# A change to a kernel

A Trainium2 kernel in raw Bass. Each change is traced through the code before it is run; then its result is given, and at the end why.

## The inputs

From the reference program:

~~~python
D_MODEL = 1024
BATCH = 1
SEQ = 256
DEPTH = 2
GRID_W = 64
CTX_LEN = 256
MLA_HEADS = 8
QK_NOPE = 64
QK_ROPE = 32
V_DIM = 64
Q_LORA = 256
KV_LORA = 128
Q_BLOCK = 128
ROPE_BASE = 10000.0
ATTN_SCALE = (QK_NOPE + QK_ROPE) ** -0.5
ATTN_W = MLA_HEADS * V_DIM
POOL_WINDOWS = (2, 4, 8, 16)
POOL_GROUPS = 4
POOL_W = D_MODEL // 2
POOL_GC = POOL_W // POOL_GROUPS
IN_W = Q_LORA + KV_LORA + QK_ROPE + POOL_W
IN_SPLITS = (Q_LORA, Q_LORA + KV_LORA, Q_LORA + KV_LORA + QK_ROPE)
MIX_W = ATTN_W + POOL_W
FNET_GROUPS = 4
FNET_GC = D_MODEL // FNET_GROUPS
D_FF_DENSE = 2816
N_EXPERTS = 8
TOP_K = 2
D_FF_EXPERT = 3584
N_EVEN = (DEPTH + 1) // 2
N_ODD = DEPTH // 2
EPS = 1e-6
kernel_name = "hybrid_mla_pool_fnet_moe_prefix_dit"
_drawn_inputs = setup_inputs
def setup_inputs(seed: int = 0) -> dict:
    key = jax.random.key(seed)
    ks = iter(jax.random.split(key, 32))
    D = D_MODEL
    HQ = MLA_HEADS * (QK_NOPE + QK_ROPE)
    HKV = MLA_HEADS * (QK_NOPE + V_DIM)
    def nrm(shape, scale):
        return jax.random.normal(next(ks), shape, jnp.float32) * scale
    return {
        "x": nrm((BATCH, SEQ, D), 1.0),
        "c": nrm((BATCH, D), 1.0),
        "ctx": nrm((BATCH, CTX_LEN, D), 1.0),
        "c_ctx": nrm((D,), 1.0),
        "ada_w": nrm((DEPTH, D, 6 * D), 0.5 * D ** -0.5),
        "ada_b": nrm((DEPTH, 6 * D), 0.02),
        "norm_mix_g": 1.0 + nrm((DEPTH, D), 0.02),
        "norm_ffn_g": 1.0 + nrm((DEPTH, D), 0.02),
        "mix_in_w": nrm((N_EVEN, D, IN_W), D ** -0.5),
        "cq_norm_g": 1.0 + nrm((N_EVEN, Q_LORA), 0.02),
        "ckv_norm_g": 1.0 + nrm((N_EVEN, KV_LORA), 0.02),
        "w_uq": nrm((N_EVEN, Q_LORA, HQ), Q_LORA ** -0.5),
        "w_ukv": nrm((N_EVEN, KV_LORA, HKV), KV_LORA ** -0.5),
        "pool_w": nrm((N_EVEN, POOL_GROUPS, POOL_GC, POOL_GC), POOL_GC ** -0.5),
        "pool_scale": 1.0 + nrm((N_EVEN, POOL_W), 0.02),
        "mix_out_w": nrm((N_EVEN, MIX_W, D), MIX_W ** -0.5),
        "ffn_w1": nrm((N_EVEN, D, D_FF_DENSE), D ** -0.5),
        "ffn_w3": nrm((N_EVEN, D, D_FF_DENSE), D ** -0.5),
        "ffn_w2": nrm((N_EVEN, D_FF_DENSE, D), D_FF_DENSE ** -0.5),
        "fnet_out_w": nrm((N_ODD, D, D), D ** -0.5),
        "router_w": nrm((N_ODD, D, N_EXPERTS), D ** -0.5),
        "moe_w1": nrm((N_ODD, N_EXPERTS, D, D_FF_EXPERT), D ** -0.5),
        "moe_w3": nrm((N_ODD, N_EXPERTS, D, D_FF_EXPERT), D ** -0.5),
        "moe_w2": nrm((N_ODD, N_EXPERTS, D_FF_EXPERT, D), D_FF_EXPERT ** -0.5),
        "final_g": 1.0 + nrm((D,), 0.02),
    }
def setup_inputs(seed=0):
    import zlib
    import numpy as np
    out = dict(_drawn_inputs(seed))
    spreads = {}
    factors = {'ctx': 4.238,
     'norm_mix_g': 6.921,
     'norm_ffn_g': 4.216,
     'cq_norm_g': 8.0,
     'ckv_norm_g': 8.0,
     'pool_scale': 6.458,
     'final_g': 2.851}
    for name, (base, spread) in spreads.items():
        noise = np.random.default_rng([zlib.crc32(name.encode()), seed]).standard_normal(out[name].shape)
        drawn = base * np.exp(spread * noise) if base else spread * noise
        out[name] = __import__('jax').numpy.asarray(drawn.astype(out[name].dtype))
    for name, factor in factors.items():
        out[name] = (out[name] * factor).astype(out[name].dtype)
    return out
~~~

## The kernel

This version passes the check below. Parts that the changes do not touch are left out, as marked.

~~~python
import math
from contextlib import ExitStack
import numpy as np
import concourse.bass as bass
from concourse import mybir
F32 = mybir.dt.float32
F32R = mybir.dt.float32r
I32 = mybir.dt.int32
ALU = mybir.AluOpType
ACT = mybir.ActivationFunctionType
AX_X = mybir.AxisListType.X
P = 128
D = 1024
KD = D // P
T = 256
# ... lines 16 to 18 left out
HEADS, NOPE, ROPE, VD = 8, 64, 32, 64
QK = NOPE + ROPE
Q_LORA, KV_LORA = 256, 128
WINDOWS = (2, 4, 8, 16)
NG = 4
GC = D // NG
F_DENSE, F_EXPERT, EXPERTS = 2816, 3584, 8
PAIR = 2 * P
GROUPS = F_DENSE // PAIR
# ... lines 28 to 31 left out
CAP = 96
MAX_ROUNDS = -(-T // CAP)
TABLE = EXPERTS * (MAX_ROUNDS + 1)
UNIT = KD * 512
UNIT_SLOTS = 3
PIECE = 2048
PIECE_SLOTS = 14
RING = PIECE_SLOTS * PIECE
SCRATCH = UNIT_SLOTS * UNIT
ADA_UNITS = 6 * D // 512
# ... lines 42 to 47 stand in the diff
_at = 0
for _name, _n in (("mix_g", 16), ("ffn_g", 16), ("final_g", 8), ("cq_g", 2), ("ckv_g", 1), ("pool_scale", 4),
                  ("ada_b", 96), ("cond", 16)):
# ... lines 51 to 55 left out
for _name, _n in (("ident", P), ("mean", P), ("before", P), ("rot", QK), ("iota8", 2 * EXPERTS),
                  ("iota", CAP), ("edge", NG * 2 * PAD), ("eps", 1)):
# ... lines 58 to 60 left out
def dense_pieces():
    order = []
    for g in range(GROUPS):
        order += [("w1", g), ("w3", g)] + ([("w2", g - 1)] if g else [])
    return order + [("w2", GROUPS - 1)]
# ... lines 66 to 70 left out
DENSE = dense_pieces()
EXPERT = expert_pieces()
PIECES = len(EXPERT)
DENSE_UNITS = -(-len(DENSE) // 2)
ADA_DENSE = {0: (0, 1), 2: (2,), 4: (3,)}
def constants():
# ... lines 77 to 112 left out
    dft = np.concatenate([chan, row], axis=1).astype(np.float32)
    return con, rope, dft
def build(nc, vec_d, con_d, rope_d, x_d, ctx_d, ada_d, mixa_d, mixb_d, attn_d, mixout_d, ffn_d,
          dft_d, fnet_d, router_d, moe_d, out_d):
    ctx = ExitStack()
    with ctx:
        def sb(name, cols, dt=F32):
            return ctx.enter_context(nc.sbuf_tensor(name, [P, cols], dt))
        def sem(name):
            return ctx.enter_context(nc.semaphore(name))
        ring = sb("ring", RING)
        split = sb("split", 6 * PIECE + 2 * KD * CAP + 2 * 4 * CAP, F32R)
# ... lines 125 to 134 left out
        bank = [ctx.enter_context(nc.psum_tensor(f"bank{b}", [P, 512], F32)) for b in range(8)]
        def view(t, at, *dims):
            n = int(np.prod(dims))
            v = t[:, at:at + n]
            if len(dims) == 2:
                return v.rearrange("p (a b) -> p a b", a=dims[0])
            if len(dims) == 3:
                return v.rearrange("p (a b c) -> p a b c", a=dims[0], b=dims[1])
            return v
# ... lines 144 to 149 left out
        scratch = SCRATCH
        square = view(ring, scratch, KD, TA)
        keys = view(ring, scratch, HEADS, TA)
        h_all = view(ring, scratch + 4096, KD, TA)
        values = view(ring, scratch + 4096, 4, HEADS * VD)
        probs = view(ring, scratch + 6144, 4, TA)
        ctxT = view(ring, scratch + 8192, KD, TC)
        queries = view(ring, scratch + 8192, HEADS, T)
        lora_sq = view(ring, scratch + 10240, 2, 512)
        rope_tmp = view(ring, scratch + 10240, 512)
        probsT = view(ring, scratch + 10240, 2, 4, T)
        mixed = view(ring, scratch + 12288, KD, T)
        pool0 = view(ring, scratch + 12288, NG, PADDED)
        cqT = view(ring, scratch + 14336, 2, T)
        ckvT = view(ring, scratch + 14848, TA)
        krT = view(ring, scratch + 15360, TA)
        ada_rows = view(ring, scratch + 15872, 512)
        square_l = view(ring, scratch, KD, T)
# ... lines 168 to 175 stand in the diff
        pool_w = view(work, 2560, NG, P)
        pool1 = view(work, 3072, NG, PADDED)
        pool2 = view(work, 3072 + NG * PADDED, NG, PADDED)
# ... lines 179 to 189 left out
        gate_at = view(work, 4800, 2, TABLE)
        assert TABLE == 32 and 3072 + 2 * NG * PADDED == 5248
        high_d = view(split, 0, SPLITS_DENSE, PIECE)
# ... lines 193 to 200 stand in the diff
            return ap.bitcast(F32)
        vec_in, con_in, x_in, ctx_in = sem("vec_in"), sem("con_in"), sem("x_in"), sem("ctx_in")
        attn_in, rope_in, router_in = sem("attn_in"), sem("rope_in"), sem("router_in")
        unit_in = [sem(f"unit_in{i}") for i in range(UNIT_SLOTS)]
        unit_free = [sem(f"unit_free{i}") for i in range(UNIT_SLOTS)]
        piece_in = [sem(f"piece_in{i}") for i in range(PIECE_SLOTS)]
        scratch_free = sem("scratch_free")
        cond_ready = sem("cond_ready")
        rows_ready, rows_taken, ada_ready, ada_taken = (
            sem("rows_ready"), sem("rows_taken"), sem("ada_ready"), sem("ada_taken"))
        rows_zero = sem("rows_zero")
        h_high, h_low = sem("h_high"), sem("h_low")
        squared, mean_ready, root_ready = sem("squared"), sem("mean_ready"), sem("root_ready")
# ... lines 214 to 225 left out
        pv_ready, pv_taken = sem("pv_ready"), sem("pv_taken")
        pool_ready, pool_taken = sem("pool_ready"), sem("pool_taken")
        proj_ready, residual = sem("proj_ready"), sem("residual")
# ... lines 229 to 236 stand in the diff
            sem("gap_ready"), sem("odds_ready"), sem("mask_ready"), sem("rank_ready"), sem("loops_ready"))
        pick_ready, gathered, x_high, x_low = sem("pick_ready"), sem("gathered"), sem("x_high"), sem("x_low")
        e_high, e_low, e_used = sem("e_high"), sem("e_low"), sem("e_used")
# ... lines 240 to 248 left out
        units, first_unit = [], {}
        def add(name, src, cols):
            first_unit.setdefault(name, len(units))
            units.append((src, cols))
        def add_ada(part):
            for u in range(4):
                add(f"ada{part}_{u}", ada_d[part // PARTS, 4 * (part % PARTS) + u], UNIT)
        for part in range(1):
            add_ada(part)
        add("mixa", mixa_d, KD * 512)
        add("mixb", mixb_d, KD * 416)
        for part in (1, 2, 3):
            add_ada(part)
        for n in range(2):
            add("mixout", mixout_d[n], KD * 512)
        for n in range(DENSE_UNITS):
            m = min(2, len(DENSE) - 2 * n)
            if n in ADA_DENSE:
                for u in ADA_DENSE[n]:
                    add(f"ada4_{u}", ada_d[1, 4 + u], UNIT)
            add(f"ffn{n}", ffn_d[n][:, 0:m * PIECE], m * PIECE)
        for u in range(2):
            add(f"ada5_{u}", ada_d[1, 8 + u], UNIT)
        add("dft", dft_d, 4 * 512)
        for n in range(2):
            add("fnet", fnet_d[n], KD * 512)
        for u in range(2, 4):
            add(f"ada5_{u}", ada_d[1, 8 + u], UNIT)
        unit_uses = [len(range(s, len(units), UNIT_SLOTS)) for s in range(UNIT_SLOTS)]
        def unit_slot(n):
            return n % UNIT_SLOTS
        def unit_wait(eng, n):
            eng.wait_ge(unit_in[unit_slot(n)], 16 * (n // UNIT_SLOTS + 1))
        def rows_of(run):
            return rstd[:, T:TA] if run == 6 else ada_rows[:, 0:P * len(RUNS[run][1])]
        def piece_view(n):
# ... lines 285 to 293 stand in the diff
        RUNS = [(part, (0, 1, 2, 3), 6, 7) for part in range(4)] + [(4, (0, 1, 2, 3), 2, 3), (5, (0, 1), 0, 1), (5, (2, 3), 7, 7)]
        RUN_OF = {(part, u): n for n, (part, us, _, _) in enumerate(RUNS) for u in us}
        PREP = [("kr", 0)] + [("q", p) for p in range(4)] + [(kind, p) for p in range(4) for kind in ("rot", "k")] \
            + [("v", p) for p in range(4)]
        PREP_BY = ["act" if kind in ("q", "k", "v") else "dve" for kind, _ in PREP]
# ... lines 299 to 309 left out
        def _(sp):
            def unit_load(n):
                src, cols = units[n]
                s = unit_slot(n)
# ... lines 314 to 319 stand in the diff
            sp.dma_start(ctxT, ctx_d).then_inc(ctx_in, 16)
            for n in range(first_unit["mixb"] + 1):
                unit_load(n)
# ... lines 323 to 358 stand in the diff
            rounds = sp.value_load(loops[0:1, 1:2], min_val=1, max_val=MAX_ROUNDS)
            with sp.If(rounds > 1):
                with sp.Fori(1, rounds) as r:
                    with sp.Fori(0, EXPERTS) as e:
                        expert_loads(e, EXPERTS * r + e)
            sp.wait_ge(out_ready, KD)
            sp.dma_start(out_d, view(ring, 0, KD * T)).then_inc(stored, 16)
            sp.wait_ge(stored, 16)
        @block.gpsimd
        def _(pool):
# ... lines 369 to 386 left out
            for g, w in enumerate(WINDOWS):
                at = (pool1 if g % 2 == 0 else pool2)[:, g, PAD - w // 2:PAD - w // 2 + T]
# ... lines 389 to 392 left out
                nc.gpsimd.tensor_tensor(at, at, pool0[:, g, PAD:PAD + T], ALU.subtract).then_inc(pooled, 1)
        @block.scalar
        def _(act):
# ... lines 396 to 403 left out
            def root(stage, source):
                act.wait_ge(mean_ready, stage + 1)
                nc.scalar.activation(rstd[:, 0:source.shape[-1]], source, ACT.Sqrt, bias=C("eps")).then_inc(root_ready, 1)
# ... lines 407 to 412 left out
            def adac(layer, part, k, who=0):
                at = 96 * layer + 2 * (KD * part + k) + who
# ... lines 415 to 422 left out
            for n in range(2):
                act.wait_ge(mixa_ready, n + 1)
                nc.scalar.activation(pool0[:, 2 * n:2 * n + 2, PAD:PAD + T],
                                     bank[1 + n][:, :].rearrange("p (a b) -> p a b", a=2), ACT.Copy).then_inc(mixa_taken, 1)
# ... lines 427 to 434 left out
            for n, (kind, p) in enumerate(PREP):
# ... lines 436 to 439 left out
                if kind == "q":
                    nc.scalar.activation(queries[0:QK, 2 * p:2 * p + 2, :],
                                         b[0:QK, :].rearrange("p (a b) -> p a b", a=2), ACT.Copy).then_inc(prep_act, 1)
                elif kind == "k":
                    nc.scalar.activation(keys[0:NOPE, 2 * p, :], b[0:NOPE, :], ACT.Copy)
                    nc.scalar.activation(keys[0:NOPE, 2 * p + 1, :], b[NOPE:P, :], ACT.Copy).then_inc(prep_act, 1)
                else:
                    nc.scalar.activation(values[:, p, :], b[:, :], ACT.Copy).then_inc(prep_act, 1)
                if (kind, p) == ("q", 3):
                    act.wait_ge(kr_roped, 1)
                    for hd in range(HEADS):
                        nc.scalar.activation(keys[NOPE:QK, hd, :], krT[NOPE:QK, :], ACT.Copy).then_inc(kr_spread, 1)
            act.wait_ge(pooled, NG)
            def turn_probs(n):
# ... lines 454 to 457 left out
                nc.scalar.activation(probsT[:, hd % 2, :, q * P:(q + 1) * P],
                                     bank[3 + n % 2][:, :].rearrange("p (a b) -> p a b", a=4), ACT.Copy).then_inc(probsT_taken, 1)
# ... lines 460 to 468 left out
                turn_probs(n)
            for g in range(NG):
# ... lines 471 to 476 stand in the diff
                    nc.scalar.activation(square_l[:, k, :], x[:, k, :], ACT.Square).then_inc(squared, 1)
            squares(0)
# ... lines 479 to 483 left out
            for q in range(len(DENSE)):
                if q % 2 == 0:
                    unit_wait(act, first_unit[f"ffn{q // 2}"])
                if q >= SPLITS_DENSE:
                    act.wait_ge(used, q - SPLITS_DENSE + 1)
                nc.scalar.activation(high_d[:, q % SPLITS_DENSE, :], piece_view(q), ACT.Copy).then_inc(high_ready, 1)
# ... lines 490 to 496 left out
                if done >= 0 and DENSE[done][0] == "w3":
# ... lines 498 to 501 left out
                    nc.scalar.activation(hidden_parts[g % 2][:, 0], hidden_tmp, ACT.Copy).then_inc(hidden_high, 1)
            squares(KD)
# ... lines 504 to 521 stand in the diff
            shifts(32, h, [(0, lambda k: adac(1, 3, k))])
            act.wait_ge(logits_ready, 1)
            nc.scalar.activation(logits_e, bank[4][0:EXPERTS, 0:T], ACT.Copy).then_inc(logits_taken, 1)
# ... lines 525 to 530 stand in the diff
                act.wait_ge(gathered, i + 1)
                for n in range(2):
                    ins = nc.scalar.activation(x_parts[:, 0, 4 * n:4 * n + 4, :],
                                               bank[5 + n][:, 0:4 * CAP].rearrange("p (a b) -> p a b", a=4), ACT.Copy)
                ins.then_inc(x_high, 1)
            def take_y(done):
                act.wait_ge(e_used, PIECES * done)
                nc.scalar.activation(y_tok[:, 0:512], bank[2][0:CAP, :], ACT.Copy).then_inc(y_act, 1)
            def hidden_top(i, b):
                act.wait_ge(e_turned, BLOCKS * i + (b + 1))
                if b > 0:
                    act.wait_ge(e_used, PIECES * i + (EXPERT.index(("w2", b - 1, 1)) + 1))
                nc.scalar.activation(hidden_e_parts[:, 0], bank[4][:, 0:4 * CAP].rearrange("p (a b) -> p a b", a=4),
                                     ACT.Copy).then_inc(e_hidden_high, 1)
            def expert(i):
                first = isinstance(i, int)
                for q in range(PIECES):
                    if not (first and q < SPLITS):
                        act.wait_ge(e_used, PIECES * i + (q - SPLITS + 1))
                        make_high(i, q)
                    if q == 2 and not first:
                        take_y(i)
                    done = EXPERT[q - SPLITS] if q >= SPLITS else None
# ... lines 554 to 562 left out
                    if q == 28:
                        act.wait_ge(spread_turned, i + 1)
                        nc.scalar.activation(spread, bank[7][0:CAP, 0:T], ACT.Copy).then_inc(spread_taken, 1)
# ... lines 566 to 577 left out
        def _(dve):
# ... lines 579 to 583 left out
            def modulation(slot, name, lo, layer, part, who=0):
                at = 96 * layer + 2 * KD * part + who
                scale = ada[:, at:at + 2 * KD - who].rearrange("p (a b) -> p a b", b=2)[:, :, 0] if who == 0 else \
                    ada[:, at - 1:at - 1 + 2 * KD].rearrange("p (a b) -> p a b", b=2)[:, :, 1]
                link(nc.vector.scalar_tensor_tensor(out=moda[:, slot * KD:(slot + 1) * KD], in0=scale, scalar=1.0,
                                                    in1=V(name)[:, lo:lo + KD], op0=ALU.add, op1=ALU.mult))
# ... lines 590 to 595 left out
            def take_ada(run):
                dve.wait_ge(ada_ready, run + 1)
                part, us, _, b = RUNS[run]
                at, n = 96 * (part // PARTS) + 32 * (part % PARTS) + 8 * us[0], 8 * len(us)
                turned = bank[b][:, 0:16 * n].rearrange("p (a b) -> p a b", b=32)
                for who in range(2):
                    out = ada[:, at:at + n].rearrange("p (a b) -> p a b", b=2)[:, :, who]
                    ins = nc.vector.tensor_tensor(out, turned[:, :, who], V("ada_b")[:, at // 2:(at + n) // 2], ALU.add)
# ... lines 604 to 607 left out
                link(nc.vector.reciprocal(rstd[:, 0:n], rstd[:, 0:n]))
            def scale(source, target, slot, lo=0):
                for k in range(KD):
# ... lines 611 to 620 stand in the diff
                                                   op0=ALU.mult, op1=ALU.add).then_inc(residual, 1)
            dve.wait_ge(vec_in, 16)
            reciprocal(0, TA)
            for k in range(KD):
                for n, source in enumerate((x, ctxT)):
                    nc.vector.tensor_tensor(h_all[:, k, n * T:(n + 1) * T], source[:, k, :],
# ... lines 627 to 677 left out
            def attended(hd):
                dve.wait_ge(pv_ready, hd + 1)
                if hd == 0:
                    dve.wait_ge(pooled, NG)
                lo = (hd % 2) * VD
                nc.vector.tensor_copy(mixed[lo:lo + VD, hd // 2, :], bank[5][lo:lo + VD, 0:T]).then_inc(pv_taken, 1)
# ... lines 684 to 711 left out
            for k in range(KD):
                dve.wait_ge(h_high, k + 1)
                at = 2 * (KD * 3 + k)
                nc.vector.scalar_tensor_tensor(out=h_parts[:, 1, k, :], in0=h[:, k, :], scalar=ada[:, at:at + 1],
                                               in1=plain(h_parts[:, 0, k, :]), op0=ALU.add, op1=ALU.subtract).then_inc(h_low, 1)
            for q in range(len(DENSE)):
                coming = q - SPLITS_DENSE
                if coming >= 0 and DENSE[coming][0] == "w3":
# ... lines 720 to 722 left out
                    if g >= 1:
                        dve.wait_ge(hidden_high, g)
                        dve.wait_ge(hidden_low, g)
# ... lines 726 to 729 left out
                nc.vector.tensor_tensor(low_d[:, q % SPLITS_DENSE, :], piece_view(q), plain(high_d[:, q % SPLITS_DENSE, :]),
                                        ALU.subtract).then_inc(low_ready, 1)
                if q % 2 or q == len(DENSE) - 1:
                    u = first_unit[f"ffn{q // 2}"]
                    dve.wait_ge(low_ready, q + 1)
                    dve.sem_inc(unit_free[unit_slot(u)], 1)
                if coming >= 0 and DENSE[coming][0] == "w3":
                    dve.wait_ge(hidden_high, g + 1)
                    nc.vector.tensor_tensor(hidden_parts[g % 2][:, 1], hidden_tmp, plain(hidden_parts[g % 2][:, 0]),
                                            ALU.subtract).then_inc(hidden_low, 1)
# ... lines 740 to 744 left out
            add_projected(None, FFN_BANKS, 0, 5)
            reciprocal(2, T)
            scale(x, h, 3)
# ... lines 748 to 766 stand in the diff
            take_rows(6)
            dve.wait_ge(logits_turned, 1)
            def cols(at, n):
                return small[:, at:at + n]
            def eights(at):
                return cols(at, 16).rearrange("p (a b) -> p a b", a=2)
            def one(at):
                return cols(at, 2).rearrange("p (a b) -> p a b", a=2)
# ... lines 775 to 779 left out
            for hot, top in ((hot1, top1), (hot2, top2)):
# ... lines 781 to 787 left out
                if hot is hot1:
# ... lines 789 to 792 left out
            nc.vector.tensor_tensor(cols(64, 2), top2[:, :, 0], top1[:, :, 0], ALU.subtract).then_inc(gap_ready, 1)
# ... lines 794 to 838 left out
            def take_y(done):
                dve.wait_ge(e_used, PIECES * done)
                nc.vector.tensor_copy(y_tok[:, 512:1024], bank[3][0:CAP, :]).then_inc(y_dve, 1)
            def add_part(pair, last_turn=False):
                for k in (2 * pair, 2 * pair + 1):
                    at = 96 + 2 * (KD * 5 + k)
                    ins = nc.vector.scalar_tensor_tensor(out=x[:, k, :], in0=bank[5 + pair % 3][:, (k % 2) * T:(k % 2) * T + T],
                                                   scalar=ada[:, at:at + 1], in1=x[:, k, :],
# ... lines 847 to 851 left out
            def hidden_rest(i, b):
                dve.wait_ge(e_hidden_high, BLOCKS * i + (b + 1))
                nc.vector.tensor_tensor(hidden_e_parts[:, 1], bank[4][:, 0:4 * CAP].rearrange("p (a b) -> p a b", a=4),
                                        plain(hidden_e_parts[:, 0]), ALU.subtract).then_inc(e_hidden_low, 1)
            def expert(i):
                first = isinstance(i, int)
                for q in range(PIECES):
                    done = EXPERT[q - SPLITS] if q >= SPLITS else None
                    if done and done[0] == "w3" and done[2] == 1:
                        b = done[1]
                        dve.wait_ge(e_gate, BLOCKS * i + (b + 1))
                        dve.wait_ge(e_used, PIECES * i + (q - SPLITS + 1))
# ... lines 864 to 870 stand in the diff
                    if q == hidden_at(0):
                        hidden_rest(i, 0)
                    if done and done[0] == "w2" and done[2] == 1 and done[1] + 1 < BLOCKS:
                        hidden_rest(i, done[1] + 1)
                    if not first and q in (9, 11, 13, 15):
# ... lines 876 to 901 left out
        def _(pe):
            mm = nc.tensor.matmul
# ... lines 904 to 906 left out
            def ada_unit(part, u):
                n, run = first_unit[f"ada{part}_{u}"], RUN_OF[part, u]
                unit_wait(pe, n)
# ... lines 910 to 917 left out
                pe.wait_ge(ada_done, 4 * part + u + 1)
                pe.sem_inc(unit_free[unit_slot(n)], 1)
                if u == RUNS[run][1][-1]:
                    pe.sem_inc(rows_ready, 1)
            def ada_turn(run):
# ... lines 923 to 925 left out
                rows = rows_of(run)
                for n in range(len(RUNS[run][1])):
                    last = nc.tensor.transpose(bank[RUNS[run][3]][:, n * P:(n + 1) * P], rows[:, n * P:(n + 1) * P], C("ident"))
                last.then_inc(ada_ready, 1)
            def mean(stage, before, source, out):
                for k in range(KD):
                    if stage:
                        pe.wait_ge(squared, before + k + 1)
                    last = mm(out, C("mean"), source[:, k, :], start=(k == 0), stop=(k == KD - 1))
                last.then_inc(mean_ready, 1)
            def project(name, source, banks, ready_sem):
                for n in range(2):
                    u = first_unit[name] + n
                    unit_wait(pe, u)
                    w = unit(u, 512)
                    for j in range(4):
                        c = 4 * n + j
                        for k in range(KD):
                            last = mm(bank[banks[c // 2]][:, (c % 2) * T:(c % 2) * T + T], w[:, k, j * P:(j + 1) * P],
                                      source[:, k, :], start=(k == 0), stop=(k == KD - 1))
                        if c % 2:
                            last.then_inc(ready_sem, 1)
# ... lines 948 to 953 stand in the diff
            ada_unit(0, 0)
            pe.wait_ge(squared, 2)
# ... lines 956 to 959 left out
            u = first_unit["mixa"]
            unit_wait(pe, u)
            w = unit(u, 512)
            for c in range(4):
                for k in range(KD):
                    if c == 0:
                        pe.wait_ge(h_latent, k + 1)
                    last = mm(bank[1 + c // 2][:, (c % 2) * T:(c % 2) * T + T], w[:, k, c * P:(c + 1) * P],
# ... lines 968 to 971 left out
            pe.sem_inc(unit_free[unit_slot(u)], 1)
            u = first_unit["mixb"]
            unit_wait(pe, u)
# ... lines 975 to 988 left out
            pe.sem_inc(unit_free[unit_slot(u)], 1)
# ... lines 990 to 994 left out
            mm(bank[1][:, :], C("mean"), lora_sq[:, 1, :], start=True, stop=True).then_inc(lora_mean, 1)
# ... lines 996 to 1038 left out
            def attend(hd):
# ... lines 1040 to 1042 left out
                lo = (hd % 2) * VD
# ... lines 1044 to 1067 left out
            pe.wait_ge(pooled, NG)
# ... lines 1069 to 1074 left out
            pe.wait_ge(pool_taken, NG)
# ... lines 1076 to 1080 left out
            for q, (kind, g) in enumerate(DENSE):
                high, low = (view(split, n * PIECE + (q % SPLITS_DENSE) * PIECE, PIECE) for n in (0, SPLITS_DENSE))
                pe.wait_ge(high_ready, q + 1)
                if kind == "w2":
                    pe.wait_ge(hidden_low, g + 1)
# ... lines 1086 to 1089 left out
                for n, (w, right) in enumerate(((high, 0), (high, 1), (low, 0))):
                    if n == 2:
                        pe.wait_ge(low_ready, q + 1)
                    if kind == "w2":
                        w = w.rearrange("p (a b) -> p a b", a=2)
                        for j in range(2):
                            for k in range(KD):
                                last = mm(bank[FFN_BANKS[k // 2]][:, (k % 2) * T:(k % 2) * T + T], w[:, j, k * P:(k + 1) * P],
                                          hidden_parts[g % 2][:, right, j, :],
                                          start=(g == 0 and n == 0 and j == 0 and k % 2 == 0),
                                          stop=(g == GROUPS - 1 and n == 2 and j == 1), skip_group_check=True)
                    else:
                        w = w.rearrange("p (a b) -> p a b", a=KD)
                        for j in range(2):
                            for k in range(KD):
                                if q == 0 and n < 2 and j == 0:
                                    pe.wait_ge(h_low if n else h_high, k + 1)
                                last = mm(bank[kind == "w3"][:, j * T:(j + 1) * T],
                                          w[:, k, j * P:(j + 1) * P], h_parts[:, right, k, :],
                                          start=(n == 0 and j == 0 and k == 0), stop=(n == 2 and k == KD - 1),
                                          skip_group_check=True)
                last.then_inc(used, 1)
                for u in ADA_DENSE.get((q + 1) // 2, ()) if q % 2 and q > 1 else ():
# ... lines 1113 to 1115 left out
            pe.wait_ge(hidden_ready, GROUPS)
            mean(2, 2 + KD, square_l, bank[2][:, 0:T])
            for u in range(2):
                ada_unit(5, u)
            ada_turn(5)
# ... lines 1121 to 1154 stand in the diff
            pe.wait_ge(router_in, 16)
            for k in range(KD):
                pe.wait_ge(h_ready, KD + k + 1)
                last = mm(bank[4][0:EXPERTS, 0:T], router[:, k, :], h[:, k, :], start=(k == 0), stop=(k == KD - 1))
# ... lines 1159 to 1170 left out
            pe.sem_inc(scratch_free, 1)
            pe.wait_ge(mask_ready, 1)
            mask, all0, all1 = small[:, 184:200], small[:, 224:232], small[:, 232:240]
            mm(bank[5][:, 0:16], C("before"), mask, start=True, stop=False)
            mm(bank[5][:, 8:16], C("mean"), all0, start=False, stop=True).then_inc(rank_ready, 1)
            mm(bank[4][:, 0:8], C("mean"), all0, start=True, stop=False)
            mm(bank[4][:, 0:8], C("mean"), all1, start=False, stop=True).then_inc(counts_ready, 1)
            def gather(i):
                pe.wait_ge(pick_ready, i + 1)
                for k in range(KD):
                    for t in range(2):
                        last = mm(bank[5 + k // 4][:, (k % 4) * CAP:(k % 4 + 1) * CAP], h_tok[:, t, k * P:(k + 1) * P],
                                  pick[:, t, :], start=(t == 0), stop=(t == 1))
                last.then_inc(gathered, 1)
            def combine(done, pair):
# ... lines 1186 to 1189 left out
                for k in (2 * pair, 2 * pair + 1):
                    last = mm(bank[5 + pair % 3][:, (k % 2) * T:(k % 2) * T + T],
                              y_tok[:, k * P:(k + 1) * P], spread, start=True, stop=True)
                last.then_inc(part_ready[pair], 1)
            def expert(i):
# ... lines 1195 to 1202 stand in the diff
                            pe.wait_ge(e_hidden_low, BLOCKS * i + (b + 1))
                            if b == 0 and not first:
                                pe.wait_ge(y_act, i)
                                pe.wait_ge(y_dve, i)
                    elif half == 0 and not (first and b == 0):
                        pe.wait_ge(e_gate if kind == "w1" else e_hidden, BLOCKS * i + b)
                    for n, (w, right) in enumerate(((high, 0), (high, 1), (low, 0))):
                        if n == 1 and q == 0:
                            pe.wait_ge(x_low, i + 1)
                        if n == 2:
                            pe.wait_ge(e_low, PIECES * i + (q + 1))
                        if kind == "w2":
                            w = w.rearrange("p (a b) -> p a b", a=2)
                            for j in range(2):
                                for m in range(2):
                                    last = mm(bank[2 + m][0:CAP, :], hidden_e_parts[:, right, 2 * half + j, :],
                                              w[:, j, m * 512:(m + 1) * 512], start=(b == 0 and half == 0 and n == 0 and j == 0),
                                              stop=(b == BLOCKS - 1 and half == 1 and n == 2 and j == 1))
                        else:
                            w = w.rearrange("p (a b) -> p a b", a=4)
                            for k in range(4):
                                last = mm(bank[kind == "w3"][0:CAP, :], x_parts[:, right, 4 * half + k, :], w[:, k, :],
# ... lines 1225 to 1260 left out
def kernel(**inputs):
# ... lines 1262 to 1266 left out
    def rows(w, cols):
        return w.reshape(KD, P, -1, cols).transpose(2, 1, 0, 3).reshape(-1, P, KD * cols)
    def dense(w1, w3, w2):
        of = {"w1": rows(w1, PAIR), "w3": rows(w3, PAIR),
              "w2": w2.reshape(GROUPS, 2, P, D).transpose(0, 2, 1, 3).reshape(GROUPS, P, PIECE)}
        pieces = [of[w][g] for w, g in DENSE] + [np.zeros((P, PIECE), np.float32)] * (len(DENSE) % 2)
# ... lines 1273 to 1278 left out
    con, rope, dft = constants()
# ... lines 1280 to 1285 left out
    low = Q_LORA + KV_LORA + ROPE
# ... lines 1287 to 1313 left out
~~~

## The check

Each version is built for the chip and then run in the instruction-level simulator with its race detector on. The run must end, and the outputs must be finite and agree with the reference within bounds. A version can fail by a data race, a semaphore race, a deadlock, NaN or inf, wrong values, a read of memory that it has not written, or a refusal by the build. The simulator fills memory that was never written with NaN and refuses most reads of bytes that still belong to an earlier tile. The race detector takes semaphore waits and drains, with what follows from them, as order. Queue order serves between TensorE's matmuls and transposes, except in the row-tile case below; on another engine it does not order a compute instruction's write after an earlier compute instruction's read, whatever the distance. It also counts as data races, when nothing orders them, two engines on one PSUM bank and 32-partition quadrant, reads included; two matmuls from different row tiles of one tiling mode into one bank and quadrant; and two Pool instructions in which different Q7 cores both read or both write the same 16 partitions, the cores being counted from each operand's start partition. A wait on an engine's compute instruction covers its earlier compute instructions. Most reads of SBUF or PSUM bytes last written under another tensor's name are refused, padding included.

## Change 1, to the kernel above

~~~diff
--- before.py
+++ after.py
@@ -42,6 +42,8 @@
 PARTS = 3
 SPLITS = 3
 SPLITS_DENSE = 2
+MIXER_BUFFERS = 3
+PRODUCTS = ((0, 0), (0, 1), (1, 0))
 PAD = 8
 PADDED = T + 2 * PAD
 VEC = {}
@@ -168,8 +170,6 @@
         h = view(ring, scratch + 4096, KD, T)
         gate_tmp = view(ring, scratch + 6144, 2, 2, T)
         hidden_tmp = view(ring, scratch + 7168, 2, T)
-        spectrum = view(ring, scratch + 8192, 2, NG, 2 * GC)
-        fourier = view(ring, scratch + 12288, KD, T)
         assert scratch + 16384 == RING
         w_uq = view(work, 0, 2, HEADS * QK)
         w_ukv = view(work, 1536, 2, HEADS * VD)
@@ -193,8 +193,11 @@
         low_d = view(split, SPLITS_DENSE * PIECE, SPLITS_DENSE, PIECE)
         h_parts = view(split, 4 * PIECE, 2, KD, T)
         hidden_parts = [view(split, 6 * PIECE + n * 2 * 2 * T, 2, 2, T) for n in range(2)]
-        high_e = view(split, 0, SPLITS, PIECE)
-        low_e = view(split, SPLITS * PIECE, SPLITS, PIECE)
+        spectrum = [view(split, n * 4096, 2, NG, 2 * GC) for n in range(2)]
+        rows_parts = [view(split, 8192 + n * 4 * T, 2, 2, T) for n in range(2)]
+        fourier = [view(split, 10240 + n * KD * T, KD, T) for n in range(2)]
+        high_e = [view(split, 2 * n * PIECE, PIECE) for n in range(SPLITS)]
+        low_e = [view(split, (2 * n + 1) * PIECE, PIECE) for n in range(SPLITS)]
         x_parts = view(split, 6 * PIECE, 2, KD, CAP)
         hidden_e_parts = view(split, 6 * PIECE + 2 * KD * CAP, 2, 4, CAP)
         def plain(ap):
@@ -229,8 +232,10 @@
         high_ready, low_ready, used = sem("high_ready"), sem("low_ready"), sem("used")
         gate_ready, hidden_ready, hidden_high, hidden_low = (
             sem("gate_ready"), sem("hidden_ready"), sem("hidden_high"), sem("hidden_low"))
-        spec_ready, spec_act, spec_dve = sem("spec_ready"), sem("spec_act"), sem("spec_dve")
-        four_ready, four_act, four_dve = sem("four_ready"), sem("four_act"), sem("four_dve")
+        mixer_high, mixer_low, mixer_used = sem("mixer_high"), sem("mixer_low"), sem("mixer_used")
+        spec_ready, spec_high, spec_low = sem("spec_ready"), sem("spec_high"), sem("spec_low")
+        rows_high, rows_low = sem("rows_high"), sem("rows_low")
+        four_ready, four_high, four_low = sem("four_ready"), sem("four_high"), sem("four_low")
         logits_ready, logits_taken, logits_turned = sem("logits_ready"), sem("logits_taken"), sem("logits_turned")
         tok_ready, tok_taken, counts_ready = sem("tok_ready"), sem("tok_taken"), sem("counts_ready")
         gap_ready, odds_ready, mask_ready, rank_ready, loops_ready = (
@@ -285,9 +290,25 @@
             u = first_unit[f"ffn{n // 2}"]
             return view(ring, unit_slot(u) * UNIT + (n % 2) * PIECE, PIECE)
         last_slots = [unit_slot(len(units) - n) for n in (3, 2, 1)]
-        SLOT_ORDER = [7, 9, 13, 10, 11, 2 * last_slots[0], 2 * last_slots[0] + 1, 12, 6] \
-            + [2 * u + n for u in last_slots[1:] for n in range(2)] + [8]
+        SLOT_ORDER = [7, 10, 11, 12, 9, 13] + [2 * u + n for u in last_slots for n in range(2)] + [6, 8]
         assert sorted(SLOT_ORDER) == list(range(PIECE_SLOTS))
+        PIECES_AFTER = {first_unit[f"ffn{n}"]: (q,) for q, n in enumerate((8, 10, 12, 14))}
+        PIECES_AFTER[first_unit["fnet"] + 1] = (4, 5)
+        MIXER = {"fnet": [(first_unit["fnet"] + n, k, 512) for n in range(2) for k in range(0, KD, 2)]}
+        MIXER_AT = {"fnet": 4096}
+        mixer_pieces, first_piece = [], {}
+        for name, pieces in MIXER.items():
+            first_piece[name] = len(mixer_pieces)
+            mixer_pieces += [(u, k, cols, MIXER_AT[name] + 2048 * (n % MIXER_BUFFERS))
+                             for n, (u, k, cols) in enumerate(pieces)]
+        def mixer_source(m):
+            u, k, cols, _ = mixer_pieces[m]
+            return view(ring, unit_slot(u) * UNIT + k * cols, 2 * cols)
+        def mixer_part(m, n):
+            _, _, cols, at = mixer_pieces[m]
+            return view(split, at + 1024 * n, 2 * cols)
+        dft_at = unit_slot(first_unit["dft"]) * UNIT
+        dft_rows = view(ring, dft_at + 4 * GC, 2, 2, T)
         def landed(q):
             return view(ring, SLOT_ORDER[q % PIECE_SLOTS] * PIECE, PIECE)
         MIX_BANKS, FFN_BANKS, FNET_BANKS = (0, 1, 4, 5), (4, 5, 6, 7), (2, 3, 4, 5)
@@ -314,6 +335,20 @@
                 if n >= UNIT_SLOTS:
                     sp.wait_ge(unit_free[s], n // UNIT_SLOTS)
                 sp.dma_start(ring[:, s * UNIT:s * UNIT + cols], src).then_inc(unit_in[s], 16)
+            def slot_free(q):
+                slot = SLOT_ORDER[q]
+                if slot in (7, 10, 11, 12):
+                    sp.wait_ge(mean_ready, 2)
+                elif slot == 9:
+                    sp.wait_ge(hidden_low, GROUPS)
+                elif slot == 13:
+                    sp.wait_ge(ada_ready, 2 * PARTS)
+                elif slot < 2 * UNIT_SLOTS:
+                    sp.wait_ge(unit_free[slot // 2], unit_uses[slot // 2])
+                elif slot == 6:
+                    sp.wait_ge(mean_ready, 4)
+                else:
+                    sp.wait_ge(scratch_free, 1)
             sp.dma_start(vec[:, :], vec_d).then_inc(vec_in, 16)
             sp.dma_start(xT[:, :], x_d).then_inc(x_in, 16)
             sp.dma_start(con[:, :], con_d).then_inc(con_in, 16)
@@ -323,36 +358,21 @@
             sp.dma_start(work[:, 0:3072], attn_d).then_inc(attn_in, 16)
             sp.dma_start(work[NOPE:QK, 5248:5760], rope_d).then_inc(rope_in, 16)
             sp.dma_start(view(work, 5760, KD * EXPERTS), router_d).then_inc(router_in, 16)
-            for n in range(first_unit["mixb"] + 1, len(units) - 2):
+            for n in range(first_unit["mixb"] + 1, len(units)):
                 unit_load(n)
-            def slot_free(q):
-                slot = SLOT_ORDER[q]
-                if slot in (7, 9):
-                    sp.wait_ge(hidden_low, GROUPS)
-                elif slot == 13:
-                    sp.wait_ge(ada_ready, 2 * PARTS)
-                elif slot in (10, 11):
-                    sp.wait_ge(four_ready, 4)
-                elif slot < 2 * UNIT_SLOTS:
-                    sp.wait_ge(unit_free[slot // 2], unit_uses[slot // 2])
-                elif slot == 12:
-                    sp.wait_ge(proj_ready, 8)
-                elif slot == 6:
-                    sp.wait_ge(mean_ready, 4)
-                else:
-                    sp.wait_ge(scratch_free, 1)
-            def expert_loads(e, i):
-                for q in range(PIECES):
+                for q in PIECES_AFTER.get(n, ()):
+                    slot_free(q)
+                    sp.dma_start(landed(q), moe_d[0, q]).then_inc(piece_in[q], 16)
+            def expert_loads(e, i, start=0):
+                for q in range(start, PIECES):
                     if not isinstance(i, int):
                         sp.wait_ge(e_low, PIECES * i + (q - PIECE_SLOTS + 1))
                     elif q >= PIECE_SLOTS:
                         sp.wait_ge(e_low, q - PIECE_SLOTS + 1)
                     else:
                         slot_free(q)
-                        if q in (3, 5):
-                            unit_load(len(units) - (2 if q == 3 else 1))
                     sp.dma_start(landed(q), moe_d[e, q]).then_inc(piece_in[q % PIECE_SLOTS], 16)
-            expert_loads(0, 0)
+            expert_loads(0, 0, start=6)
             with sp.Fori(1, EXPERTS) as e:
                 expert_loads(e, e)
             sp.wait_ge(loops_ready, 1)
@@ -471,6 +491,12 @@
                 act.wait_ge(pool_ready, g // 2 + 1)
                 nc.scalar.activation(mixed[:, NG + g, :], bank[3 + g // 2][:, (g % 2) * T:(g % 2) * T + T], ACT.Copy,
                                      scale=V("pool_scale")[:, g:g + 1]).then_inc(pool_taken, 1)
+            def mixer_highs(name, lo=0, hi=None):
+                for m in range(first_piece[name] + lo, first_piece[name] + (len(MIXER[name]) if hi is None else hi)):
+                    if m - first_piece[name] >= MIXER_BUFFERS:
+                        act.wait_ge(mixer_used, m - MIXER_BUFFERS + 1)
+                    unit_wait(act, mixer_pieces[m][0])
+                    nc.scalar.activation(mixer_part(m, 0), mixer_source(m), ACT.Copy).then_inc(mixer_high, 1)
             def squares(need):
                 for k in range(KD):
                     act.wait_ge(residual, need + k + 1)
@@ -504,18 +530,20 @@
             root(2, bank[2][:, 0:T])
             act.wait_ge(ada_taken, 4)
             shifts(24, h, [(0, lambda k: adac(1, 0, k))])
-            for f in range(0, 8, 2):
+            unit_wait(act, first_unit["dft"])
+            nc.scalar.activation(rows_parts[0], dft_rows, ACT.Copy).then_inc(rows_high, 1)
+            for f in range(8):
                 act.wait_ge(spec_ready, f + 1)
-                nc.scalar.activation(spectrum[:, f // NG, f % NG, :], bank[2 + f % 4][:, :], ACT.Copy).then_inc(spec_act, 1)
-            for f in (0, 2):
+                nc.scalar.activation(spectrum[0][:, f // NG, f % NG, :], bank[2 + f % 4][:, :], ACT.Copy).then_inc(spec_high, 1)
+            for f in range(4):
                 act.wait_ge(four_ready, f + 1)
-                nc.scalar.activation(fourier[:, 2 * f:2 * f + 2, :],
-                                     bank[(6, 7, 0, 1)[f]][:, :].rearrange("p (a b) -> p a b", a=2), ACT.Copy).then_inc(four_act, 1)
+                nc.scalar.activation(fourier[0][:, 2 * f:2 * f + 2, :],
+                                     bank[(6, 7, 0, 1)[f]][:, :].rearrange("p (a b) -> p a b", a=2), ACT.Copy).then_inc(four_high, 1)
+            mixer_highs("fnet")
             def make_high(i, q):
                 act.wait_ge(piece_in[q % PIECE_SLOTS], 16 * (PIECES // PIECE_SLOTS) * i + 16 * (q // PIECE_SLOTS + 1))
-                nc.scalar.activation(high_e[:, q % SPLITS, :], landed(q), ACT.Copy).then_inc(e_high, 1)
-            for q in range(SPLITS):
-                make_high(0, q)
+                nc.scalar.activation(high_e[q % SPLITS], landed(q), ACT.Copy).then_inc(e_high, 1)
+            make_high(0, 0)
             squares(2 * KD)
             root(3, bank[6][:, 0:T])
             act.wait_ge(ada_taken, 6)
@@ -525,6 +553,8 @@
             for f in range(4):
                 act.wait_ge(tok_ready, f + 1)
                 nc.scalar.activation(h_tok[:, f // 2, (f % 2) * 512:(f % 2) * 512 + 512], bank[f][:, :], ACT.Copy).then_inc(tok_taken, 1)
+            for q in range(1, SPLITS):
+                make_high(0, q)
             act.wait_ge(gap_ready, 1)
             nc.scalar.activation(small[:, 66:68], small[:, 64:66], ACT.Exp).then_inc(odds_ready, 1)
             def take_gathered(i):
@@ -611,10 +641,23 @@
                     nc.vector.scalar_tensor_tensor(out=target[:, k, lo:lo + T], in0=source[:, k, :],
                                                    scalar=moda[:, slot * KD + k:slot * KD + k + 1],
                                                    in1=rstd[:, lo:lo + T], op0=ALU.mult, op1=ALU.mult).then_inc(scaled, 1)
+            def mixer_lows(name, lo=0, hi=None):
+                for m in range(first_piece[name] + lo, first_piece[name] + (len(MIXER[name]) if hi is None else hi)):
+                    dve.wait_ge(mixer_high, m + 1)
+                    nc.vector.tensor_tensor(mixer_part(m, 1), mixer_source(m), plain(mixer_part(m, 0)),
+                                            ALU.subtract).then_inc(mixer_low, 1)
+                    u = mixer_pieces[m][0]
+                    if m + 1 == len(mixer_pieces) or mixer_pieces[m + 1][0] != u:
+                        dve.wait_ge(mixer_low, m + 1)
+                        dve.sem_inc(unit_free[unit_slot(u)], 1)
             def add_projected(n, banks, layer, part):
                 for k in range(KD):
-                    if k % 2 == 0 and n is not None:
-                        dve.wait_ge(proj_ready, 4 * n + k // 2 + 1)
+                    if k % 2 == 0 and n == 0:
+                        dve.wait_ge(proj_ready, k // 2 + 1)
+                    if k % 4 == 0 and n == 1:
+                        dve.wait_ge(proj_ready, 4 + k // 4 + 1)
+                    if k % 4 == 2 and n == 1:
+                        dve.wait_ge(mixer_used, first_piece["fnet"] + 4 * (k // 4 + 1))
                     at = 96 * layer + 2 * (KD * part + k)
                     nc.vector.scalar_tensor_tensor(out=x[:, k, :], in0=bank[banks[k // 2]][:, (k % 2) * T:(k % 2) * T + T],
                                                    scalar=ada[:, at:at + 1], in1=x[:, k, :],
@@ -748,19 +791,23 @@
             take_rows(5)
             take_ada(5)
             modulation(4, "ffn_g", KD, 1, 4)
-            for f in range(1, 8, 2):
-                dve.wait_ge(spec_ready, f + 1)
-                nc.vector.tensor_copy(spectrum[:, f // NG, f % NG, :], bank[2 + f % 4][:, :]).then_inc(spec_dve, 1)
-            for f in (1, 3):
-                dve.wait_ge(four_ready, f + 1)
-                nc.vector.tensor_copy(fourier[:, 2 * f:2 * f + 2, :],
-                                      bank[(6, 7, 0, 1)[f]][:, :].rearrange("p (a b) -> p a b", a=2)).then_inc(four_dve, 1)
+            def rest(source, parts):
+                return nc.vector.tensor_tensor(parts[1], source, plain(parts[0]), ALU.subtract)
+            dve.wait_ge(rows_high, 1)
+            rest(dft_rows, rows_parts).then_inc(rows_low, 1)
+            for f in range(8):
+                dve.wait_ge(spec_high, f + 1)
+                rest(bank[2 + f % 4][:, :], [p[:, f // NG, f % NG, :] for p in spectrum]).then_inc(spec_low, 1)
+            for f in range(4):
+                dve.wait_ge(four_high, f + 1)
+                rest(bank[(6, 7, 0, 1)[f]][:, :].rearrange("p (a b) -> p a b", a=2),
+                     [p[:, 2 * f:2 * f + 2, :] for p in fourier]).then_inc(four_low, 1)
+            mixer_lows("fnet")
             def make_low(i, q):
                 dve.wait_ge(e_high, PIECES * i + (q + 1))
-                nc.vector.tensor_tensor(low_e[:, q % SPLITS, :], landed(q), plain(high_e[:, q % SPLITS, :]),
+                nc.vector.tensor_tensor(low_e[q % SPLITS], landed(q), plain(high_e[q % SPLITS]),
                                         ALU.subtract).then_inc(e_low, 1)
-            for q in range(SPLITS):
-                make_low(0, q)
+            make_low(0, 0)
             add_projected(1, FNET_BANKS, 1, 2)
             reciprocal(3, T)
             scale(x, h, 4)
@@ -864,7 +911,7 @@
                         if not (first and b == 0):
                             dve.wait_ge(e_turned, BLOCKS * i + b)
                         nc.vector.tensor_tensor(hidden_e, gate_e, bank[1][0:CAP, :], ALU.mult).then_inc(e_hidden, 1)
-                    if not (first and q < SPLITS):
+                    if not (first and q == 0):
                         make_low(i, q)
                     if q == 2 and not first:
                         take_y(i)
@@ -948,6 +995,25 @@
                     ready_count[0] += 2
                     pe.wait_ge(ready_sem, ready_count[0])
                     pe.sem_inc(unit_free[unit_slot(u)], 1)
+            def project_parts(name, source, banks):
+                for m in range(first_piece[name], first_piece[name] + len(MIXER[name])):
+                    u, k0, cols, _ = mixer_pieces[m]
+                    n = u - first_unit[name]
+                    parts = [mixer_part(m, part).rearrange("p (a b) -> p a b", a=2) for part in range(2)]
+                    pe.wait_ge(mixer_high, m + 1)
+                    for left, right in PRODUCTS:
+                        if left == 1:
+                            pe.wait_ge(mixer_low, m + 1)
+                        for j in range(4):
+                            c = 4 * n + j
+                            for k in range(2):
+                                last = mm(bank[banks[c // 2]][:, (c % 2) * T:(c % 2) * T + T], parts[left][:, k, j * P:(j + 1) * P],
+                                          source[right][:, k0 + k, :],
+                                          start=((left, right) == PRODUCTS[0] and k0 + k == 0 and c % 2 == 0),
+                                          stop=((left, right) == PRODUCTS[-1] and k0 + k == KD - 1), skip_group_check=True)
+                            if (left, right) == PRODUCTS[-1] and k0 == KD - 2 and j == 1:
+                                last.then_inc(proj_ready, 1)
+                    last.then_inc(mixer_used, 1)
             ready_count = [0]
             pe.wait_ge(con_in, 16)
             pe.wait_ge(cond_ready, 1)
@@ -1121,34 +1187,33 @@
             u = first_unit["dft"]
             unit_wait(pe, u)
             chan = view(ring, unit_slot(u) * UNIT, 2, 2 * GC)
-            rows = view(ring, unit_slot(u) * UNIT + 4 * GC, 2, 2, T)
             pe.wait_ge(h_ready, KD)
             for f in range(8):
                 t, g = f // NG, f % NG
                 if f >= 4:
-                    pe.wait_ge(spec_dve if f % 2 else spec_act, f // 2 - 1)
+                    pe.wait_ge(spec_low, f - 3)
                 for k in range(2):
                     last = mm(bank[2 + f % 4][:, :], h[:, 2 * g + k, t * P:(t + 1) * P], chan[:, k, :],
                               start=(k == 0), stop=(k == 1))
                 last.then_inc(spec_ready, 1)
-            pe.wait_ge(spec_act, 4)
-            pe.wait_ge(spec_dve, 4)
+            pe.wait_ge(spec_low, 8)
+            pe.wait_ge(rows_low, 1)
+            pe.sem_inc(unit_free[unit_slot(u)], 1)
             pe.wait_ge(ada_taken, 6)
             for c in range(KD):
                 n = 0
-                for t in range(2):
-                    for part in range(2):
+                for part in range(2):
+                    for t in range(2):
                         at = part * GC + (c % 2) * P
-                        last = mm(bank[(6, 7, 0, 1)[c // 2]][:, (c % 2) * T:(c % 2) * T + T],
-                                  spectrum[:, t, c // 2, at:at + P], rows[:, part, t, :], start=(n == 0), stop=(n == 3))
-                        n += 1
+                        for left, right in PRODUCTS:
+                            last = mm(bank[(6, 7, 0, 1)[c // 2]][:, (c % 2) * T:(c % 2) * T + T],
+                                      spectrum[left][:, t, c // 2, at:at + P], rows_parts[right][:, part, t, :],
+                                      start=(n == 0), stop=(n == 11))
+                            n += 1
                 if c % 2:
                     last.then_inc(four_ready, 1)
-            pe.wait_ge(four_ready, 4)
-            pe.sem_inc(unit_free[unit_slot(u)], 1)
-            pe.wait_ge(four_act, 2)
-            pe.wait_ge(four_dve, 2)
-            project("fnet", fourier, FNET_BANKS, proj_ready)
+            pe.wait_ge(four_low, 4)
+            project_parts("fnet", fourier, FNET_BANKS)
             mean(3, 2 + 2 * KD, square_l, bank[6][:, 0:T])
             for u in range(2, 4):
                 ada_unit(5, u)
@@ -1195,8 +1260,7 @@
                 first = isinstance(i, int)
                 pe.wait_ge(x_high, i + 1)
                 for q, (kind, b, half) in enumerate(EXPERT):
-                    high = view(split, (q % SPLITS) * PIECE, PIECE)
-                    low = view(split, (SPLITS + q % SPLITS) * PIECE, PIECE)
+                    high, low = high_e[q % SPLITS], low_e[q % SPLITS]
                     pe.wait_ge(e_high, PIECES * i + (q + 1))
                     if kind == "w2":
                         if half == 0:
~~~

### Trace

1. Hunks in diff order.
 - Constants: `MIXER_BUFFERS = 3`, `PRODUCTS`.
 - `spectrum` and `fourier` leave scratch 8192.. and 12288.. of `ring`.
 - `split` gains `spectrum[2]`, `rows_parts[2]`, `fourier[2]`; `high_e`/`low_e` are interleaved.
 - Semaphores: `mixer_*`, `spec_*`, `rows_*`, `four_*` renamed or added.
 - New `SLOT_ORDER`, `PIECES_AFTER`, mixer tables, `dft_rows`.
 - SP: `slot_free` moved with new waits, all units after `mixb` loaded in one loop, six expert pieces loaded early.
 - ACT: `mixer_highs`, all spec/four copies, `make_high(0, 1..2)` delayed.
 - DVE: `mixer_lows`, `add_projected` waits, residual subtractions, only `make_low(0, 0)` early.
 - PE: `project_parts`, 12-product row transform, `dft` released earlier, list views in `expert`.

2. Unit numbers. ada0 is 0-3, mixa 4, mixb 5, ada1-3 6-17, mixout 18-19. Dense has 33 pieces, 17 units and four ada4 units: ffn0=22, ffn1=23, ffn2=25, ffn3=26, ffn4=28, then ffn n = 24+n up to 40. ada5_0/1 are 41/42, dft 43 (slot 1), fnet 44 (slot 2) and 45 (slot 0), ada5_2/3 46/47 (slots 1, 2). `last_slots` is [0,1,2], so `SLOT_ORDER` is 7,10,11,12,9,13,0,1,2,3,4,5,6,8. That is a permutation of 14, and the assertion holds.

3. Do early pieces overwrite live scratch? Pieces 0-3 go to slots 7,10,11,12 after `mean_ready` 2. Slot 7 (scratch 2048-4096) held `square` and `keys`. Slots 10-11 held `ctxT`, `queries`, `lora_sq`, `rope_tmp` and `probsT`. Slot 12 held `mixed` and `pool0`. The second mean waits `squared`, which follows `residual`, which follows the mixout `proj_ready`, so attention, pooling and every PE read of `mixed` are finished. The dense phase uses `square_l` (0-2048, slot 6), `h` (4096-6144, slot 8), `gate_tmp`/`hidden_tmp` (slot 9) and `ada_rows` (15872, slot 13). None is in these four slots, and their later tenants have moved to `split`.

4. Slots 9 and 13. Piece 4 waits `hidden_low` 11, after the last `hidden_tmp` read. Piece 5 waits `ada_ready` 6, which is run 5's transposes; run 6 uses `rstd[:, T:TA]`. Both areas are dead by then.

5. Can SP lock up? Piece 0 follows the load of unit 32, which needs unit 29 released inside the dense loop, hence after mean 2. Unit 45 needs unit 42 (released by `ada_unit(5, 1)`), then `ada_ready` 6 comes directly after on PE. Unit 46 needs dft's 15th release on slot 1. Unit 47 needs unit 44's release by DVE. PE needs 46/47 only after `mean(3, ...)`, which depends on units 44/45, already issued. `expert_loads` from q=6 then waits 16 uses of each unit slot, `mean_ready` 4 and `scratch_free`. Each is produced without pieces 6 and up: ACT and DVE ask only for pieces 0-2 before that. No cycle appears.

6. dft release. PE does `pe.wait_ge(spec_low, 8)` and `pe.wait_ge(rows_low, 1)` before the increment. `spec_low` 8 follows `spec_high` 8 and `spec_ready` 8, so `chan` is read out. `rows_low` follows `rows_high`, so both ACT and DVE reads of `dft_rows` are over. ACT had `unit_wait`; DVE is ordered by `rows_high`. The offset `dft_at + 4 * GC` = +1024, size 1024, equals the old `rows`.

7. `split` map (14592 columns): spectrum 0-8192, rows 8192-10240, fourier 10240-14336; mixer buffers 4096-10240; `high_e`/`low_e` pairs at 0, 4096 and 8192, ending at 12288; `x_parts` from 12288. Does the row copy hit `h_parts` (8192-12288) while dense still reads it? ACT is past `root(2)`, which waits `mean_ready` 3, issued by PE after the whole dense loop; a TensorE completion covers its earlier matmuls. `high_d`, `low_d` and `hidden_parts` fall under the same wait, with their DVE reads covered by `low_ready`/`hidden_low`.

8. Spectrum loop. f=0: PE fills bank 2, ACT copies, DVE subtracts after `spec_high` 1. f=4 writes bank 2 again after `spec_low` 1, which implies ACT's read too. f=7 waits `spec_low` 4, bank 5. ACT and DVE read one bank in turn only, since DVE waits for ACT. DVE has one PSUM input, one SBUF input; the output is SBUF.

9. Row transform. For each c, 2 parts × 2 t × 3 products = 12 matmuls, `start` at 0, `stop` at 11. For odd c the start clears the bank's bits, but the even half is complete. Banks 6,7,0,1 are free: the FFN result was consumed before `h_ready`, and `ada_taken` 6 clears bank 1. The part/t order swap changes only addition order. ACT writes `fourier[0]`, DVE `fourier[1]`; PE waits `four_low` 4.

10. Mixer buffers, m=0: 4096-5120 high and 5120-6144 low, over `spectrum[1]`; ACT has passed `four_ready` 4, so PE's reads are done, and DVE follows through `mixer_high`. m=2 lands on the row parts, same wait. m=3 reuses buffer 0 after `mixer_used` 1, and PE waited `mixer_low` 1 before finishing, so DVE's read of the high part is over too. m=7 waits `mixer_used` 5 (m=4), the same buffer 1. Source offset k*512, length 1024, is two k rows of the unit. DVE releases unit 44 at m=3 and 45 at m=7 after waiting its own `mixer_low`; ACT's read is implied.

11. Open groups in `project_parts`. Only even c with k=0 in product (0,0) has `start`. c=0 clears bank 2, then c=1 starts without it and finds clear bits, so it overwrites; later products add, as the Trainium skill's PSUM page states for disjoint columns in one bank. Banks 2-5 are free since `spec_low` 8.

12. Counts in `add_projected(1)`. mixout left `proj_ready` at 4. Unit 44's last piece makes it 5 at j==1 (bank 2 complete), unit 45 makes it 6 (bank 4 complete). DVE waits 5 at k=0, 6 at k=4, `mixer_used` 4 at k=2 (bank 3) and 8 at k=6 (bank 5). PE is on another bank each time. `ready_count` is no longer used after mixout in the printed lines.

13. Expert start. `make_high(0, 0)` writes 0-2048 and `make_low(0, 0)` 2048-4096: spectrum[0], finished at `four_ready` 4 and outside the mixer buffers. Could piece 1's high (4096-6144) hit mixer m=6? It now follows `squares(2 * KD)`, whose residuals follow `mixer_used` 8. Piece 2's low at 10240 over `fourier[0]` is a DVE write after the same DVE wait. DVE's condition changed to `first and q == 0`, so lows 1 and 2 are made in the loop; ACT's stays `q < SPLITS`, matching three early highs. `e_high`/`e_low` totals remain one per piece. PE reads the same list views.

14. Operands: matmul pairs are both F32R; `rows_parts` copies have three free dimensions, all contiguous, within the four pairs an operand carries. The dropped low×low product matches the scheme the dense stage already uses, so precision should hold.

15. The riskiest access is the early load into slots 10-12, closed by `sp.wait_ge(mean_ready, 2)` together with the move to `split`. Next is the mixer buffer over the row parts, closed by ACT's `four_ready` waits. No fault found; the forecast is a pass, with slight doubt for unseen views and the builder.

Verdict before the run: it passes the check (chance of passing: 88 in 100).

### Result

The version passed the check.

## Why change 1 passed

A near version failed with a data race:

~~~text
RaceCondition: Single-core race (core 0)
WRITE(split) without proper synchronization with prior op READ(split) which is PE instruction #2731, but this WRITE is only synchronized with PE instructions through #2722.
Prior Instruction I-6155 :  PE Matmult out=[dt.float32@bank2_set:[[512, 128], [1, 256]]] in=[dt.float32r@split_set+12288:[[14592, 128], [1, 256]], dt.float32r@split_set+4096:[[14592, 128], [1, 128]]] start_tensor_calc=False stop_tensor_calc=False tile_size=(128, 128) tile_position=(0, 0) 
[cut]
~~~

From that version to this one:

~~~diff
--- before.py
+++ after.py
@@ -653,6 +653,10 @@
             def add_projected(n, banks, layer, part):
                 for k in range(KD):
-                    if k % 2 == 0 and n is not None:
-                        dve.wait_ge(proj_ready, 4 * n + k // 2 + 1)
+                    if k % 2 == 0 and n == 0:
+                        dve.wait_ge(proj_ready, k // 2 + 1)
+                    if k % 4 == 0 and n == 1:
+                        dve.wait_ge(proj_ready, 4 + k // 4 + 1)
+                    if k % 4 == 2 and n == 1:
+                        dve.wait_ge(mixer_used, first_piece["fnet"] + 4 * (k // 4 + 1))
                     at = 96 * layer + 2 * (KD * part + k)
                     nc.vector.scalar_tensor_tensor(out=x[:, k, :], in0=bank[banks[k // 2]][:, (k % 2) * T:(k % 2) * T + T],
@@ -992,5 +996,5 @@
                     pe.wait_ge(ready_sem, ready_count[0])
                     pe.sem_inc(unit_free[unit_slot(u)], 1)
-            def project_parts(name, source, banks, ready_sem):
+            def project_parts(name, source, banks):
                 for m in range(first_piece[name], first_piece[name] + len(MIXER[name])):
                     u, k0, cols, _ = mixer_pieces[m]
@@ -1008,7 +1012,7 @@
                                           start=((left, right) == PRODUCTS[0] and k0 + k == 0 and c % 2 == 0),
                                           stop=((left, right) == PRODUCTS[-1] and k0 + k == KD - 1), skip_group_check=True)
-                            if (left, right) == PRODUCTS[-1] and k0 == KD - 2 and c % 2:
-                                last.then_inc(ready_sem, 1)
-                    pe.sem_inc(mixer_used, 1)
+                            if (left, right) == PRODUCTS[-1] and k0 == KD - 2 and j == 1:
+                                last.then_inc(proj_ready, 1)
+                    last.then_inc(mixer_used, 1)
             ready_count = [0]
             pe.wait_ge(con_in, 16)
@@ -1210,5 +1214,5 @@
                     last.then_inc(four_ready, 1)
             pe.wait_ge(four_low, 4)
-            project_parts("fnet", fourier, FNET_BANKS, proj_ready)
+            project_parts("fnet", fourier, FNET_BANKS)
             mean(3, 2 + 2 * KD, square_l, bank[6][:, 0:T])
             for u in range(2, 4):
~~~

The tightest spot is buffer reuse in `split`. Piece m=3 takes the 2048 columns at 4096 that m=0 used, and ACT is let in by `act.wait_ge(mixer_used, m - MIXER_BUFFERS + 1)`. That holds because `last.then_inc(mixer_used, 1)` rides on the piece's last matmul, and matmuls complete in program order, so value 1 covers every read of m=0.

The near version used `pe.sem_inc(mixer_used, 1)`, with no wait on PE's own completion before it. Its message names a matmul reading `split_set+4096` (m=0, high part, j=0) with moving operand `split_set+12288` (`fourier[1]`) into bank 2: the first matmul of product (0,1). The later write was ordered only through #2722. The writer is cut; likely it is ACT's m=3 copy.

The rule comes from the Trainium skill's PSUM page: a trailing sequencer instruction's increment may fire with the matmul still in flight, while an increment attached to the matmul means completion. The message agrees.

The rest of the edit fits around this: `proj_ready` moves to `j == 1`, so the j=3 matmul carries only `mixer_used`, and DVE waits for 4 and 8 of `mixer_used` before reading banks 3 and 5. Whether one matmul could carry both increments was not run.

On a chip. No chip run of this version is shown, and a pass in the simulator leaves that open.

The trace in hindsight. The forecast was right. Step 10 decided it, with step 12 for the new counts (5, 6, then `mixer_used` 4 and 8). Step 10, however, took `mixer_used` 1 as proof that the reads were over and never quoted `last.then_inc(mixer_used, 1)`, the property the near version lacked; step 15 ranked the early load into slots 10-12 as riskiest instead. Steps 3 and 9 lean partly on left-out attention and dense lines, and step 14's precision claim was an estimate. The pass settles, in the simulator, the doubts about unseen views, precision and the builder.

To carry over. When a TensorE loop hands a reused SBUF buffer back to another engine, check that the semaphore increment is attached to the last matmul reading it or to a later one, or that a completion wait or a drain precedes a standalone `sem_inc`; then recount the waits for any increment moved to make room.
